# A change to a kernel

A Trainium2 kernel in Tile. Each change is traced through the code before it is run; then its result is given, and at the end why.

## The inputs

From the reference program:

~~~python
D_MODEL = 1024
BATCH = 1
SEQ = 1024
DEPTH = 1
MIX_WIDTH = D_MODEL
MLSTM_WIDTH = D_MODEL // 2
MLSTM_HEADS = 4
MLSTM_HEAD_DIM = MLSTM_WIDTH // MLSTM_HEADS
CHUNK = 64
CONV_WIDTH = 4
POOL_WIDTH = MIX_WIDTH - MLSTM_WIDTH
POOL_WINDOWS = (2, 4, 8, 16)
POOL_GROUP = POOL_WIDTH // len(POOL_WINDOWS)
N_IN = 4 * MLSTM_WIDTH + 2 * MLSTM_HEADS + POOL_WIDTH
MEM_LEN = 256
XATTN_HEADS = 4
XATTN_HEAD_DIM = D_MODEL // XATTN_HEADS
N_EXPERTS = 16
N_GROUPS = 4
EXPERTS_PER_GROUP = N_EXPERTS // N_GROUPS
TOP_K = 2
D_EXPERT = D_MODEL // 4
MOE_BLOCK = 128
DEEPNORM_ALPHA = (2 * DEPTH) ** 0.25
DEEPNORM_BETA = (8 * DEPTH) ** -0.25
LN_EPS = 1e-5
kernel_name = "hybrid_mlstm_pool_memxattn_groupmoe_deepnorm"
_drawn_inputs = setup_inputs
def setup_inputs(seed: int = 0) -> dict:
    key = jax.random.key(seed)
    ks = jax.random.split(key, 24)
    f32 = jnp.float32
    D, L_ = D_MODEL, DEPTH
    beta = DEEPNORM_BETA
    nrm = lambda k, shape, s: jax.random.normal(k, shape, f32) * s
    col_scale = jnp.asarray(np.concatenate([
        np.ones(2 * MLSTM_WIDTH), np.full(MLSTM_WIDTH, beta), np.ones(MLSTM_WIDTH + 2 * MLSTM_HEADS),
        np.full(POOL_WIDTH, beta)]).astype(np.float32))
    kv_scale = jnp.asarray(np.concatenate([np.ones(D), np.full(D, beta)]).astype(np.float32))
    return {
        "x": nrm(ks[0], (BATCH, SEQ, D), 1.0),
        "mem": nrm(ks[1], (BATCH, MEM_LEN, D), 1.0),
        "w_in": nrm(ks[2], (L_, D, N_IN), D ** -0.5) * col_scale,
        "b_i": nrm(ks[3], (L_, MLSTM_HEADS), 0.1),
        "b_f": jnp.linspace(3.0, 6.0, MLSTM_HEADS, dtype=f32)[None, :] + nrm(ks[4], (L_, MLSTM_HEADS), 0.1),
        "conv_qk": nrm(ks[5], (L_, CONV_WIDTH, 2 * MLSTM_WIDTH), CONV_WIDTH ** -0.5),
        "head_norm_g": 1.0 + nrm(ks[6], (L_, MLSTM_WIDTH), 0.05),
        "pool_w": nrm(ks[7], (L_, len(POOL_WINDOWS), POOL_GROUP, POOL_GROUP), POOL_GROUP ** -0.5),
        "pool_scale": 1.0 + nrm(ks[8], (L_, POOL_WIDTH), 0.1),
        "w_mix_out": nrm(ks[9], (L_, MIX_WIDTH, D), MIX_WIDTH ** -0.5 * beta),
        "ln_mix_g": 1.0 + nrm(ks[10], (L_, D), 0.05),
        "ln_mix_b": nrm(ks[11], (L_, D), 0.02),
        "w_xq": nrm(ks[12], (L_, D, D), D ** -0.5),
        "w_xkv": nrm(ks[13], (L_, D, 2 * D), D ** -0.5) * kv_scale,
        "w_xo": nrm(ks[14], (L_, D, D), D ** -0.5 * beta),
        "ln_x_g": 1.0 + nrm(ks[15], (L_, D), 0.05),
        "ln_x_b": nrm(ks[16], (L_, D), 0.02),
        "router_w": nrm(ks[17], (D, N_EXPERTS), D ** -0.5),
        "router_bias": nrm(ks[18], (N_EXPERTS,), 0.01),
        "w_gate": nrm(ks[19], (L_, N_EXPERTS, D, D_EXPERT), D ** -0.5 * beta),
        "w_up": nrm(ks[20], (L_, N_EXPERTS, D, D_EXPERT), D ** -0.5 * beta),
        "w_down": nrm(ks[21], (L_, N_EXPERTS, D_EXPERT, D), D_EXPERT ** -0.5 * beta),
        "ln_moe_g": 1.0 + nrm(ks[22], (L_, D), 0.05),
        "ln_moe_b": nrm(ks[23], (L_, D), 0.02),
    }
def setup_inputs(seed=0):
    import zlib
    import numpy as np
    out = dict(_drawn_inputs(seed))
    spreads = {}
    factors = {'b_i': 174.604,
     'head_norm_g': 4.965,
     'pool_scale': 2.95,
     'router_bias': 3.05,
     'ln_moe_b': 2.913}
    for name, (base, spread) in spreads.items():
        noise = np.random.default_rng([zlib.crc32(name.encode()), seed]).standard_normal(out[name].shape)
        drawn = base * np.exp(spread * noise) if base else spread * noise
        out[name] = __import__('jax').numpy.asarray(drawn.astype(out[name].dtype))
    for name, factor in factors.items():
        out[name] = (out[name] * factor).astype(out[name].dtype)
    return out
~~~

## The kernel

This version passes the check below. Parts that the changes do not touch are left out, as marked.

~~~python
import math
from contextlib import ExitStack
import concourse.bass as bass
import concourse.tile as tile
from concourse import mybir
from concourse.masks import make_identity
from concourse._compat import with_exitstack
F32 = mybir.dt.float32
F32R = mybir.dt.float32r
I32 = mybir.dt.int32
U32 = mybir.dt.uint32
AF = mybir.ActivationFunctionType
ALU = mybir.AluOpType
AX = mybir.AxisListType
P = 128
D = 1024
T = 1024
NT = T // P
NK = D // P
H = 4
M = 256
NE = 16
FE = 256
L = 128
NC = T // L
ALPHA = 2.0 ** 0.25
EPS = 1e-5
# ... lines 28 to 37 left out
def trunk_kernel(ctx: ExitStack, tc: tile.TileContext, a, out, dbg=None):
    nc = tc.nc
    vec, act, pool, pe, sp = nc.vector, nc.scalar, nc.gpsimd, nc.tensor, nc.sync
    const = ctx.enter_context(tc.tile_pool(name="const", bufs=1))
    slabs = ctx.enter_context(tc.tile_pool(name="slabs", bufs=NSLAB))
    work = ctx.enter_context(tc.tile_pool(name="work", bufs=NW4))
    lnp = ctx.enter_context(tc.tile_pool(name="lnp", bufs=1))
    tiny = ctx.enter_context(tc.tile_pool(name="tiny", bufs=2))
# ... lines 46 to 48 left out
    dram = ctx.enter_context(tc.tile_pool(name="dram", bufs=1, space=bass.MemoryType.DRAM))
    def slab_r(name):
        return slabs.tile([P, SLAB], F32R, tag="S", name=name)
    def slab_f(name):
        return slabs.tile([P, SLAB], F32, tag="S", name=name)
    def w4(name, dtype=F32):
        return work.tile([P, W4], dtype, tag="w4", name=name)
    def mm(name):
        return ps_mm.tile([P, 1024], F32, tag="mm", name=name)
    def sm(name):
        return ps_sm.tile([P, 512], F32, tag="sm", name=name)
    def split(hi, lo, src, sub=vec):
        act.activation(hi, src, AF.Copy)
        sub.tensor_tensor(lo, src, hi.bitcast(F32), op=ALU.subtract)
    def mm3(ps, lhi, llo, rhi, rlo, first, last):
# ... lines 64 to 70 stand in the diff
            b = zB_order[len(zB_w)]
            raw = w4(f"wbr{b}")
            sp.dma_start(raw[:, :1024], a["wB"][b])
# ... lines 74 to 86 stand in the diff
        xr = w4(f"xr{j}")
        sp.dma_start(xr[:, :T], a["xT"][j])
        wr = w4(f"war{j}")
        sp.dma_start(wr[:, :1032], a["wA"][j])
        s = slab_r(f"xs{j}")
        split(s[:, :1024], s[:, 1024:2048], xr[:, :T])
        xs.append(s)
        s = slab_r(f"was{j}")
        split(s[:, :1032], s[:, 1032:2064], wr[:, :1032])
        was.append(s)
    def xhi(j, lo, n):
        return xs[j][:, lo:lo + n]
    def xlo(j, lo, n):
        return xs[j][:, 1024 + lo:1024 + lo + n]
    ident = const.tile([P, P], F32, name="ident")
    make_identity(nc, ident)
    mhalf = const.tile([P, 4], F32, name="mhalf")
    pool.memset(mhalf, -0.5)
# ... lines 105 to 108 left out
    ii = w4("ii", I32)[:, :P]
# ... lines 110 to 118 left out
    tok1 = const.tile([P, NT], F32, name="tok1")
    vec.tensor_scalar(tok1, ii[:, :NT], 1.0, None, op0=ALU.add)
# ... lines 121 to 126 left out
    vec.tensor_tensor(pe16, pe16, ip, op=ALU.add)
    esel = const.tile([P, NE], F32, name="esel")
    vec.tensor_scalar(esel, iota16, pe16, None, op0=ALU.is_equal)
    rc16 = const.tile([P, 16], F32, name="rc16")
    vec.tensor_scalar(rc16, iota16, 1.0, None, op0=ALU.add)
# ... lines 132 to 134 left out
    gd = dram.tile([2, 32, L], F32, name="gd")
# ... lines 136 to 142 left out
    psc = const.tile([P, 4], F32, name="psc")
# ... lines 144 to 152 left out
    def va(c):
        return vs[c // 4][:, (c % 4) * 516:(c % 4 + 1) * 516].rearrange("p (h e) -> p h e", h=H)
# ... lines 155 to 159 left out
    def zA_mms(ps, t, j):
        for q in range(3):
            o = q * 344
            dst = ps[0][:, q * 512:q * 512 + 344] if q < 2 else ps[1][:, :344]
# ... lines 164 to 200 left out
    act.activation(afg, afg, AF.Exp, scale=-1.0)
    act.activation(lsp, afg, AF.Ln, bias=1.0)
    vec.scalar_tensor_tensor(lsp, fgt, 0.0, lsp, op0=ALU.min, op1=ALU.subtract)
    z32, bb, aa, cm = c32("z32"), c32("bb"), c32("aa"), c32("cm")
    vec.memset(z32, 0.0)
    vec.tensor_tensor_scan(bb, lsp, z32, 0.0, op0=ALU.add, op1=ALU.add)
    vec.tensor_tensor(aa, igt, bb, op=ALU.subtract)
    vec.tensor_tensor_scan(cm, aa, aa, -BIG, op0=ALU.max, op1=ALU.max)
    mrow_ps = sm("mrow_ps")
    pe.transpose(mrow_ps[:1, :32], cm[:, 127:128], ident[:32, :32])
    pe.transpose(mrow_ps[:1, 32:64], bb[:, 127:128], ident[:32, :32])
    mab = const.tile([1, 2, NC, H], F32, name="mab")
    vec.tensor_copy(mab[:, :, :, :].rearrange("p a c h -> p (a c h)"), mrow_ps[:1, :64])
    mch = const.tile([1, NC + 1, H], F32, name="mch")
    vec.memset(mch[:, 0, :], 0.0)
    for h in range(H):
        vec.tensor_tensor_scan(mch[:, 1:, h], mab[:, 0, :, h], mab[:, 1, :, h], 0.0, op0=ALU.max, op1=ALU.add)
    mpT = sm("mpT")
    pe.transpose(mpT[:32, :1], mch[:, :NC, :].rearrange("p c h -> p (c h)"), ident[:1, :1])
    mprev, gmx, ngl = c32("mprev", 1), c32("gmx"), c32("ngl", 1)
    vec.tensor_copy(mprev, mpT[:32, :1])
    vec.tensor_scalar(gmx, cm, mprev, None, op0=ALU.max)
    vec.tensor_scalar(ngl, gmx[:, 127:128], -1.0, None, op0=ALU.mult)
    emt, intr, wst, sot = c32("emt"), c32("intr"), c32("wst"), c32("sot", 1)
    vec.tensor_tensor(emt, bb, gmx, op=ALU.add)
    act.activation(intr, gmx, AF.Exp, bias=mprev, scale=-1.0)
    act.activation(emt, emt, AF.Exp, scale=-1.0)
    act.activation(wst, aa, AF.Exp, bias=ngl)
    act.activation(sot, mprev, AF.Exp, bias=ngl)
    sp.dma_start(gd[0], gmx)
    sp.dma_start(gd[1], intr)
    sp.dma_start(sod[0, :], sot)
    sob = const.tile([P, NC, H], F32, name="sob")
    sp.dma_start(sob[:, :, :].rearrange("p c h -> p (c h)"), sod[0, :].partition_broadcast(P))
    cT = sm("cT")
    for n, src in enumerate((aa, wst, emt)):
        pe.transpose(cT[:, n * 32:(n + 1) * 32], src, ident[:32, :32])
    acol = const.tile([P, NC, H], F32, name="acol")
    wcol = const.tile([P, NC, H], F32, name="wcol")
    ecol = const.tile([P, NC, H], F32, name="ecol")
    for n, dst in enumerate((acol, wcol)):
        vec.tensor_copy(dst[:, :, :].rearrange("p c h -> p (c h)"), cT[:, n * 32:(n + 1) * 32])
    vec.tensor_scalar(ecol[:, :, :].rearrange("p c h -> p (c h)"), cT[:, 64:96], math.sqrt(L), None, op0=ALU.mult)
    qs = [slab_f(f"qs{i}") for i in range(2)]
    ks = [slab_f(f"ks{i}") for i in range(2)]
    def qv(c):
# ... lines 247 to 254 stand in the diff
        pool.memset(zt[:, :3], 0.0)
        act.activation(zt[:, 3:1027], ps, AF.Copy)
        vec.tensor_scalar(cv[:, :1024], zt[:, 3:1027], cw[:, b, 3:4], None, op0=ALU.mult)
        for j in (2, 1, 0):
            vec.scalar_tensor_tensor(cv[:, :1024], zt[:, j:j + 1024], cw[:, b, j:j + 1], cv[:, :1024], op0=ALU.mult, op1=ALU.add)
        act.activation(zt[:, :1024], cv[:, :1024], AF.Sigmoid)
        dst = qs if b < 4 else ks
# ... lines 262 to 267 stand in the diff
        s = slab_r(name)
        split(s[:, :1024], s[:, 1024:2048], raw[:, :1024])
        return s
    def token_product(ps, xT_, w, j0=0, j1=NK):
        for j in range(j0, j1):
            for o in (0, 512):
                mm3(ps[:, o:o + 512], xT_[:, j * P:(j + 1) * P], xT_[:, 1024 + j * P:1024 + (j + 1) * P],
                    w[j][:, o:o + 512], w[j][:, 1024 + o:1024 + o + 512], j == 0, j == NK - 1)
    def transposed(src, name):
        ps = mm(f"tp_{name}")
        for j in range(NK):
            pe.transpose(ps[:, j * P:(j + 1) * P], src[:, j * P:(j + 1) * P], ident)
        return ps
    def transposed_parts(src, name):
        ps = transposed(src, name)
        s = slab_r(f"T_{name}")
        split(s[:, :1024], s[:, 1024:2048], ps[:, :])
        return s
    def paired(name):
        held = []
        def row(t):
            while len(held) <= t // 2:
                held.append(slab_f(f"{name}{len(held)}"))
            return held[t // 2][:, (t % 2) * 1024:(t % 2) * 1024 + 1024]
        return row
    def ln_load(g, b):
        gt, bt = lnp.tile([P, D], F32, tag="lg", name=g), lnp.tile([P, D], F32, tag="lb", name=b)
        sp.dma_start(gt, a[g].partition_broadcast(P))
        sp.dma_start(bt, a[b].partition_broadcast(P))
        return gt, bt
    def layer_norm(x, gb, name, mode):
        mv = tiny.tile([P, 2], F32, tag="mv", name=f"mv_{name}")
        sc = tiny.tile([P, 1], F32, tag="sc", name=f"sc_{name}")
        nb = tiny.tile([P, 1], F32, tag="nb", name=f"nb_{name}")
        if mode == "act":
            sq = slab_f(f"sq_{name}")[:, :D]
            act.activation(sq, x, AF.Copy, accum_out=mv[:, :1])
            vec.tensor_scalar(mv[:, :1], mv[:, :1], 1.0 / D, None, op0=ALU.mult)
            vec.tensor_scalar(nb, mv[:, :1], -1.0, None, op0=ALU.mult)
            act.activation(sq, x, AF.Square, bias=nb, accum_out=mv[:, 1:2])
            vec.tensor_scalar(sc, mv[:, 1:2], 1.0 / D, EPS, op0=ALU.mult, op1=ALU.add)
        else:
            st = tiny.tile([P, 2, 6], F32, tag="st", name=f"st_{name}")
            for k in range(2):
                vec.bn_stats(st[:, k, :], x[:, k * 512:k * 512 + 512])
            vec.bn_aggr(mv, st)
            vec.tensor_scalar(sc, mv[:, 1:2], EPS, None, op0=ALU.add)
        pool.tensor_tensor(sc, sc, mhalf[:, :1], op=ALU.pow)
        if mode == "vec":
            vec.scalar_tensor_tensor(x, x, mv[:, :1], gb[0], op0=ALU.subtract, op1=ALU.mult)
            vec.scalar_tensor_tensor(x, x, sc, gb[1], op0=ALU.mult, op1=ALU.add)
        else:
            vec.scalar_tensor_tensor(nb, mv[:, :1], -1.0, sc, op0=ALU.mult, op1=ALU.mult)
# ... lines 321 to 508 stand in the diff
        if len(wos) < 8:
            wos.append(weight(a["wxo"][len(wos)], f"wo{len(wos)}"))
    nxt = transposed_parts(x1(0), "x1_0")
    for t in range(NT):
        cur = nxt
        if t + 1 < NT:
            nxt = transposed_parts(x1(t + 1), f"x1_{t + 1}")
        else:
            wo_prep()
            wo_prep()
        ps = mm(f"sc{t}")
        token_product(ps, cur, As)
        nm = tiny.tile([P, 2, H], F32, tag="nm", name=f"nm{t}")
        vec.reduce_max(nm[:, 0, :], ps[:, :].rearrange("p (h m) -> p h m", h=H), axis=AX.X)
        vec.tensor_scalar(nm[:, 0, :], nm[:, 0, :], -1.0 / 16.0, None, op0=ALU.mult)
        pr = pr_(t)
        for h in range(H):
            act.activation(pr[:, h * M:(h + 1) * M], ps[:, h * M:(h + 1) * M], AF.Exp, bias=nm[:, 0, h:h + 1], scale=1.0 / 16.0,
                           accum_out=nm[:, 1, h:h + 1])
        vec.reciprocal(nm[:, 1, :], nm[:, 1, :])
        pr4 = pr.rearrange("p (h m) -> p h m", h=H)
        pool.tensor_tensor(pr4, pr4, nm[:, 1, :, None].to_broadcast([P, H, M]), op=ALU.mult)
    vws = []
    for h in range(H):
        for mc in range(2):
            wo_prep()
            ps = mm(f"vwp{h}_{mc}")
            for dc in range(2):
                b = 8 + 2 * h + dc
                for half in range(2):
                    o = half * 512
                    mm3(ps[:, o:o + 512], kvp(b, 0, mc * P, P), kvp(b, 1, mc * P, P),
                        wos[2 * h + dc][:, o:o + 512], wos[2 * h + dc][:, 1024 + o:1024 + o + 512], dc == 0, dc == 1)
            s = slab_r(f"vws{h}_{mc}")
            split(s[:, :1024], s[:, 1024:2048], ps[:, :])
            vws.append(s)
    gb2 = ln_load("g2", "b2")
    x2 = paired("x2s")
    lists_acc = const.tile([P, 2 * P], F32, name="lists_acc")
    cnt = const.tile([P, NE], F32, name="cnt")
    def tt(name, n, dtype=F32):
        tag = name.rstrip("0123456789")
        return (tiny if tag in ("rs", "ref", "rohs") else tiny1).tile([P, n], dtype, tag=tag, name=name)
    rawbuf, fetched = [], [0]
    experts = {}
    def expert(key, ev):
        src = a["wgu"][bass.ds(ev, 1), :, :].rearrange("o p f -> p (o f)")
# ... lines 556 to 564 left out
        def piece(q, sub=vec):
            raw = bufs[q // 2][:, (q % 2) * 1024:(q % 2 + 1) * 1024]
# ... lines 567 to 651 left out
        vec.scalar_tensor_tensor(cd, kk, float(NE), ef, op0=ALU.mult, op1=ALU.add)
# ... lines 653 to 691 left out
    def split_some(n, upto):
        while n > 0 and splits and order.index(splits[0][0]) <= upto:
            _, piece, done = splits.pop(0)
# ... lines 695 to 706 left out
        vec.tensor_scalar(off, src, 0.0, float(NONE), op0=ALU.is_equal, op1=ALU.mult)
        vec.scalar_tensor_tensor(dst, src, -1.0, off, op0=ALU.add, op1=ALU.add)
    first = {}
# ... lines 710 to 722 left out
        first.update(fc=fc, fe=fe, fei=fei, fcol=fcol)
# ... lines 724 to 733 left out
        first.update(bonus=bonus, bsel=bsel)
# ... lines 735 to 750 left out
        first.update(idx=ixe, gate=gce)
# ... lines 752 to 763 left out
        ps = b_turn(xb, name)
# ... lines 765 to 773 left out
        ps = sm(f"gup{name}")
# ... lines 775 to 782 left out
    def b_fold(hp, name):
        hT = tiny.tile([P, H * 129], F32R, tag="C", name=f"hbT{name}")
# ... lines 785 to 801 left out
    def block_down(wts, hT, ix, gc, name):
        yp = mm(f"yp{name}")
        b_out(yp, wts, hT)
# ... lines 805 to 808 left out
    def o_order():
        cps = routes[7]["more"][:, :NE]
        key, keyc, pos, kjnk = tt("key", NE), tt("keyc", 1), tt("pos", 1), tt("kjnk", NE)
        vec.scalar_tensor_tensor(key, cps, 16.0, first["bonus"], op0=ALU.mult, op1=ALU.add)
        vec.scalar_tensor_tensor(kjnk, key, 1.0, esel, op0=ALU.mult, op1=ALU.mult, accum_out=keyc)
        vec.tensor_scalar(kjnk, key, keyc, 0.0, op0=ALU.is_gt, op1=ALU.add, accum_out=pos)
        perm = const.tile([P, NE], F32, name="perm")
        vec.tensor_scalar(perm, iota16, pos, None, op0=ALU.is_equal)
        pbd = w4("pbd")[:, :P]
        vec.tensor_tensor(pbd.rearrange("p (k i) -> p k i", k=8), kmask[:, :, None].to_broadcast([P, 8, NE]),
                          perm[:, None, :].to_broadcast([P, 8, NE]), op=ALU.mult)
        cntp = const.tile([P, 1], F32, name="cntp")
        vec.scalar_tensor_tensor(kjnk, cps, 1.0, esel, op0=ALU.mult, op1=ALU.mult, accum_out=cntp)
        fin.update(perm=perm, pbd=pbd, cntp=cntp, lsum=w4("lsum"))
    def o_sum():
        vec.tensor_tensor(fin["lsum"][:, :2 * P], lists_acc, routes[7]["la"], op=ALU.add)
    def o_lists():
        fin["ips"] = sm("ips")
# ... lines 827 to 835 left out
        fin["gsl"] = const.tile([P, P], F32, name="gsl")
        vec.tensor_copy(fin["gsl"], fin["ips"][:, P:2 * P])
    def o_load():
        for i in order[NEARLY:]:
            add_expert(i, nc.values_load(fin["erow"][:, i:i + 1], engines=SPE, min_val=0, max_val=NE - 1))
    def col(i, k):
        if i < 2 and k == 0:
            return first["idx"][:, i:i + 1], first["gate"][:, i:i + 1]
        r = k * NE + i
        return fin["idx"][:, r:r + 1], fin["gsl"][:, r:r + 1]
# ... lines 846 to 855 stand in the diff
        S["T", t] = s = slab_r(f"T_p{t}")
        act.activation(s[:, :1024], S["tp", t], AF.Copy)
    def p_lo(t):
        s = S["T", t]
        vec.tensor_tensor(s[:, 1024:2048], S["tp", t], s[:, :1024].bitcast(F32), op=ALU.subtract)
    def xa(t, j):
        if j == 0:
            S["xa", t] = mm(f"xa{t}")
        token_product(S["xa", t], S["T", t], vws, j, j + 1)
    def n_sum(t):
        vec.scalar_tensor_tensor(x2(t), x1(t), ALPHA, S["xa", t], op0=ALU.mult, op1=ALU.add)
    def n_stats(t):
        S["ln", t] = mv, sc, nb = [tiny.tile([P, n], F32, tag=g, name=f"{g}_n2_{t}") for g, n in (("mv", 2), ("sc", 1), ("nb", 1))]
        st = tiny.tile([P, 2, 6], F32, tag="st", name=f"st_n2_{t}")
        for k in range(2):
            vec.bn_stats(st[:, k, :], x2(t)[:, k * 512:k * 512 + 512])
        vec.bn_aggr(mv, st)
        vec.tensor_scalar(sc, mv[:, 1:2], EPS, None, op0=ALU.add)
    def n_scale(t):
        sc = S["ln", t][1]
        pool.tensor_tensor(sc, sc, mhalf[:, :1], op=ALU.pow)
    def n_shift(t):
        mv, sc, nb = S["ln", t]
        vec.scalar_tensor_tensor(nb, mv[:, :1], -1.0, sc, op0=ALU.mult, op1=ALU.mult)
    def n_norm(t):
        mv, sc, nb = S["ln", t]
        act.activation(x2(t), x2(t), AF.Identity, bias=nb, scale=sc)
# ... lines 883 to 885 left out
        vec.tensor_tensor(x2(t), x2(t), gb2[1], op=ALU.add)
    def n_vec(t):
        mv, sc, nb = S["ln", t]
        vec.scalar_tensor_tensor(x2(t), x2(t), mv[:, :1], gb2[0], op0=ALU.subtract, op1=ALU.mult)
        vec.scalar_tensor_tensor(x2(t), x2(t), sc, gb2[1], op0=ALU.mult, op1=ALU.add)
    def x_store(t):
        sp.dma_start(xd[t * P:(t + 1) * P, :], x2(t))
    def a_scale(t):
        S["xal", t] = w4(f"xal{t}")
        act.activation(S["xal", t][:, :D], x2(t), AF.Copy, scale=ALPHA)
    def a_store(t):
        sp.dma_start(yd[t * P:(t + 1) * P, :], S["xal", t][:, :D])
    B0 = 15.0
    for t in range(NT):
        B = B0 * t
        end = B + B0
# ... lines 902 to 909 left out
        if t < 6:
# ... lines 911 to 914 left out
            x, lg, group, pick, gate, rank, place, late = (end + o for o in (10.6, 16.3, 18.1, 18.3, 21.3, 24.1, 24.6, 29.3))
        elif t == 6:
            at(end + 0.4, n_vec, t)
            x, lg, group, pick, gate, rank, place, late = (end + o for o in (6.0, 11.0, 12.8, 20.6, 20.7, 22.0, 22.2, 25.5))
        else:
            at(end + 0.4, n_vec, t)
            x, lg, group, pick, gate, rank, place, late = (end + o for o in (5.3, 7.8, 10.8, 11.0, 12.95, 12.9, 13.3, 16.0))
# ... lines 922 to 961 left out
    def e_split(k, eng):
        _, piece, done = first["pieces"][k]
# ... lines 964 to 973 left out
    for n, k in enumerate((4, 5, 10, 11)):
        at(E + 2.0 + 3.6 * n, e_split, k, pool)
    def eb_turn(n):
        S["xb", n] = b_turn(gathered[n], f"{n}")
    def eb_parts(n):
        S["xbT", n] = s = b_slot()
        split(s[:, :1024], s[:, 1024:2048], S["xb", n][:, :])
    def eb_hidden(n, j):
        if j == 0:
            S["gup", n] = mm(f"gup{n}")
        b_hidden(S["gup", n][:, :512], experts[f"{blocks[n][0]}"], S["xbT", n], j, j + 1)
    def eb_gate(n):
        S["hb", n] = hb = w4(f"hb{n}")
        act.activation(hb[:, :FE], S["gup", n][:, :FE], AF.Silu if n else AF.Sigmoid)
    def eb_act(n):
        hb, ps = S["hb", n], S["gup", n]
# ... lines 990 to 992 left out
    def eb_flip(n):
        b_flip(S["gup", n][:, 512:], S["hb", n])
    def eb_fold(n):
        S["hT", n] = b_fold(S["gup", n][:, 512:], f"{n}")
    def eb_out(n):
        S["yp", n] = mm(f"yp{n}")
        b_out(S["yp", n], experts[f"{blocks[n][0]}"], S["hT", n])
    def eb_store(n):
        b_store(S["yp", n], *col(*blocks[n]), f"{n}")
# ... lines 1002 to 1004 left out
    for j in range(NK):
        at(E + 0.15 + 0.65 * j, eb_hidden, 0, j)
        at(E + 6.5 + 0.85 * j, eb_hidden, 1, j)
    at(E + 5.8, eb_gate, 0)
    at(E + 10.6, eb_act, 0)
    at(E + 11.4, eb_flip, 0)
    at(E + 11.5, eb_fold, 0)
    at(E + 13.2, eb_out, 0)
    at(E + 15.9, eb_store, 0)
    at(E + 13.0, eb_gate, 1)
    at(E + 13.4, eb_act, 1)
    at(E + 16.1, eb_flip, 1)
# ... lines 1017 to 1025 stand in the diff
        perm, cntp, idx, gsl = fin["perm"], fin["cntp"], fin["idx"], fin["gsl"]
        pps = sm("pps")
        pe.matmul(pps[:NE, NE:NE + 1], perm[:NE, :], ip[:NE, :], start=True, stop=True)
        pe.matmul(pps[:NE, NE + 1:NE + 2], perm[:NE, :], cntp[:NE, :], start=True, stop=True)
        pcol = c16("pcol", 2)
        vec.tensor_copy(pcol, pps[:NE, NE:NE + 2])
        need, thr = c16("need", 8), c16("thr", 8)
        vec.tensor_scalar(thr, iota[:NE, :8], float(P), None, op0=ALU.mult)
        pool.memset(thr[:, :1], BIG)
        pool.affine_select(out=thr[:, 1:2], in_=thr[:, 1:2], pattern=[[0, 1]], compare_op=ALU.is_ge, fill=BIG, base=-NDOUBLE, channel_multiplier=1)
        vec.tensor_scalar(need, thr, pcol[:, 1:2], None, op0=ALU.is_lt)
        nrow, nscan, z8 = c16("nrow", 1), c16("nscan", 8), c16("z8", 8)
        vec.memset(z8, 0.0)
        vec.reduce_sum(nrow, need, axis=AX.X)
        vec.tensor_tensor_scan(nscan, need, z8, 0.0, op0=ALU.add, op1=ALU.add)
        xps = sm("xps")
# ... lines 1042 to 1047 left out
        vec.tensor_tensor(ohx, nscan[:, :, None].to_broadcast([NE, 8, NE]), it1[:, None, :].to_broadcast([NE, 8, NE]), op=ALU.is_equal)
# ... lines 1049 to 1052 left out
        lps = sm("lps")
# ... lines 1054 to 1063 left out
    for n in range(2, len(blocks)):
        i, k = blocks[n]
        last = not any(b[0] == i for b in blocks[n + 1:])
        wts = experts[f"{i}"]
        cur = parts
# ... lines 1069 to 1073 left out
        ahead = n if n < 4 else order.index(i) + 1
# ... lines 1075 to 1077 left out
        hT = block_turn(hb, f"{n}")
# ... lines 1079 to 1102 left out
    def z_op(op, t):
        y = ys[t]
        mv, sc, nb = z_tile(t)
        if op == "s":
            st = tiny.tile([P, 2, 6], F32, tag="st", name=f"st_n3_{t}")
# ... lines 1108 to 1144 left out
def kernel(**inputs):
# ... lines 1146 to 1181 left out
    aps = {n: nc.dram_tensor(f"in_{n}", v.shape, mybir.dt.from_np(v.dtype), kind="ExternalInput").ap() for n, v in arrays.items()}
# ... lines 1183 to 1187 left out
~~~

## The check

Each version is built for the chip and then run in the instruction-level simulator with its race detector on. The run must end, and the outputs must be finite and agree with the reference within bounds. A version can fail by a data race, a semaphore race, a deadlock, NaN or inf, wrong values, a read of memory that it has not written, or a refusal by the build. The simulator fills memory that was never written with NaN and refuses most reads of bytes that still belong to an earlier tile. Tile gives a tile its slot at its first write; tiles of one tag take their slots in the order in which the code first writes them, while other ready work may be reordered; a deadlock over slots is found when the kernel is built.

## Change 1, to the kernel above

~~~diff
--- before.py
+++ after.py
@@ -64,7 +64,7 @@
         pe.matmul(ps, lhi, rhi, start=first, stop=False)
         pe.matmul(ps, lhi, rlo, start=False, stop=False)
         pe.matmul(ps, llo, rhi, start=False, stop=last)
-    zB_order = [0, 4, 1, 5, 2, 6, 3, 7, 11, 10, 9, 8]
+    zB_order = [11, 0, 4, 1, 5, 10, 2, 6, 3, 7, 9, 8]
     zB_w = []
     def zB_prep():
         if len(zB_w) < len(zB_order):
@@ -74,13 +74,15 @@
             s = slab_r(f"wb{b}")
             split(s[:, :1024], s[:, 1024:2048], raw[:, :1024])
             zB_w.append(s)
+    def zB_part(ps, n, half, j):
+        s = zB_w[n]
+        mm3(ps[:, half * 512:half * 512 + 512], s[:, j * P:(j + 1) * P], s[:, 1024 + j * P:1024 + (j + 1) * P],
+            xhi(j, half * 512, 512), xlo(j, half * 512, 512), j == 0, j == NK - 1)
     def zB(n):
-        s = zB_w[n]
         ps = mm(f"zB{n}")
         for half in range(2):
             for j in range(NK):
-                mm3(ps[:, half * 512:half * 512 + 512], s[:, j * P:(j + 1) * P], s[:, 1024 + j * P:1024 + (j + 1) * P],
-                    xhi(j, half * 512, 512), xlo(j, half * 512, 512), j == 0, j == NK - 1)
+                zB_part(ps, n, half, j)
         return ps
     xs, was = [], []
     for j in range(NK):
@@ -247,8 +249,7 @@
         return qs[c // 4][:, :2048].rearrange("p (h t) -> p h t", h=H)[:, :, (c % 4) * P:(c % 4 + 1) * P]
     def kv(c):
         return ks[c // 4][:, :2048].rearrange("p (h t) -> p h t", h=H)[:, :, (c % 4) * P:(c % 4 + 1) * P]
-    for n in range(8):
-        zB_prep()
+    def qk_block(n):
         ps = zB(n)
         b = zB_order[n]
         zt, cv = w4(f"zt{b}"), w4(f"cv{b}")
@@ -262,6 +263,48 @@
         for half in range(2):
             pool.tensor_tensor(dst[half][:, (b % 4) * 512:(b % 4 + 1) * 512], zt[:, half * 512:half * 512 + 512],
                                cv[:, half * 512:half * 512 + 512], op=ALU.mult)
+    pwt = lnp.tile([P, D], F32, tag="lg", name="pwt")[:, :512].rearrange("p (g d) -> p g d", g=4)
+    sp.dma_start(pwt, a["pw"])
+    pms = [slab_f(f"pms{i}") for i in range(2)]
+    U = {}
+    def u_copy(g, ps):
+        U[g] = u, wa, wb = w4(f"u{g}"), w4(f"wa{g}"), w4(f"wb{g}")
+        for x in (u, wa, wb):
+            pool.memset(x[:, :16], 0.0)
+        act.activation(u[:, 16:1040], ps, AF.Copy)
+    def u_sums(g):
+        u, wa, wb = U[g]
+        cur, wn = u, (wa, wb)
+        for k in range(g + 1):
+            pool.tensor_tensor(wn[0][:, 16:1040], cur[:, 16:1040], cur[:, 16 - (1 << k):1040 - (1 << k)], op=ALU.add)
+            cur, wn = wn[0], wn[::-1]
+        U[g] = u, cur, wn[0]
+    def u_mean(g):
+        u, cur, pl = U[g]
+        w = 2 << g
+        vec.scalar_tensor_tensor(pl[:, :1024], cur[:, 16:1040], 1.0 / w, u[:, 16:1040], op0=ALU.mult, op1=ALU.subtract)
+        vec.tensor_tensor(cur[:, 16:16 + w], cur[:, 16:16 + w], rc16[:, :w], op=ALU.mult)
+        vec.tensor_tensor(pl[:, :w], cur[:, 16:16 + w], u[:, 16:16 + w], op=ALU.subtract)
+        U[g] = pl
+    def u_product(g, half):
+        pp = sm(f"pp{g}_{half}")
+        pe.matmul(pp, pwt[:, g, :], U[g][:, half * 512:half * 512 + 512], start=True, stop=True)
+        act.activation(pms[half][:, g * 512:g * 512 + 512], pp, AF.Copy, scale=psc[:, g:g + 1])
+    for n in range(10):
+        zB_prep()
+        if zB_order[n] < 8:
+            qk_block(n)
+        else:
+            g = zB_order[n] - 8
+            u_copy(g, zB(n))
+            u_sums(g)
+            u_mean(g)
+        for m, g in ((2, 3), (7, 2)):
+            if n == m:
+                for half in range(2):
+                    u_product(g, half)
+    zB_prep()
+    zB_prep()
     def weight(src, name):
         raw = w4(f"{name}r")
         sp.dma_start(raw[:, :1024], src)
@@ -321,188 +364,287 @@
             act.activation(x, x, AF.Identity, bias=nb, scale=sc)
             pool.tensor_tensor(x, x, gb[0], op=ALU.mult)
             pool.tensor_tensor(x, x, gb[1], op=ALU.add)
-    chunks = {}
     def v4(x):
         return x.rearrange("p (h t) -> p h t", h=H)
     def n_of(x, h):
         o = (h // 2) * 512 + (h % 2) * 129
         return x[:, o:o + 129]
-    def mlstm_1(c):
-        t1, t2 = w4(f"t1_{c}"), w4(f"t2_{c}")
-        chunks[c] = t1, t2
-        gb, kw, qi = t1[:, :512], t1[:, 512:1024], t2[:, :512]
-        sp.dma_start(gb, gd[0, 4 * c:4 * c + 4, :].rearrange("h t -> (h t)").partition_broadcast(P))
+    K = {}
+    def c_load(c):
+        K["t", c] = t1 = w4(f"t1_{c}")
+        sp.dma_start(t1[:, :512], gd[0, 4 * c:4 * c + 4, :].rearrange("h t -> (h t)").partition_broadcast(P))
+        if c in (1, 2):
+            if c == 1:
+                K["early"] = lnp.tile([P, D], F32, tag="lb", name="qi_early")
+            K["qi", c] = K["early"][:, (c - 1) * 512:c * 512]
+        elif c > 2:
+            K["qi", c] = w4(f"qi{c}")[:, :512]
+        if c > 0:
+            sp.dma_start(K["qi", c], gd[1, 4 * c:4 * c + 4, :].rearrange("h t -> (h t)").partition_broadcast(P))
+    def c_mask(c):
+        gb = K["t", c][:, :512]
         pool.affine_select(out=v4(gb), in_=v4(gb), pattern=[[0, H], [1, L]], compare_op=ALU.is_ge, fill=BIG, base=0, channel_multiplier=-1)
+    def c_inter(c):
         if c > 0:
-            sp.dma_start(qi, gd[1, 4 * c:4 * c + 4, :].rearrange("h t -> (h t)").partition_broadcast(P))
-            pool.tensor_tensor(v4(qi), v4(qi), qv(c), op=ALU.mult)
+            pool.tensor_tensor(v4(K["qi", c]), v4(K["qi", c]), qv(c), op=ALU.mult)
+    def c_exp(c):
+        gb = K["t", c][:, :512]
         for h in range(H):
             act.activation(gb[:, h * L:(h + 1) * L], gb[:, h * L:(h + 1) * L], AF.Exp, bias=acol[:, c, h:h + 1], scale=-1.0)
-        sps = sm(f"sps{c}")
+    def c_scores(c):
+        K["sps", c] = sps = sm(f"sps{c}")
         for h in range(H):
             pe.matmul(sps[:, h * L:(h + 1) * L], kv(c)[:, h, :], qv(c)[:, h, :], start=True, stop=True)
-        vec.tensor_tensor(gb, gb, sps, op=ALU.mult)
+    def c_weigh(c):
+        gb = K["t", c][:, :512]
+        vec.tensor_tensor(gb, gb, K["sps", c], op=ALU.mult)
+    def c_turn(c):
         if c < NC - 1:
-            kT = sm(f"kT{c}")
+            K["kT", c] = kT = sm(f"kT{c}")
             for h in range(H):
                 pe.transpose(kT[:, h * L:(h + 1) * L], kv(c)[:, h, :], ident)
-            vec.tensor_tensor(v4(kw), v4(kT[:, :]), wcol[:, c, :, None].to_broadcast([P, H, L]), op=ALU.mult)
-    def mlstm_2(c):
-        t1, t2 = chunks[c]
-        pt, kw, qi, hn = t1[:, :512], t1[:, 512:1024], t2[:, :512], t2[:, 512:1024]
-        nps = mm(f"nps{c}")
+    def c_keys(c):
+        if c < NC - 1:
+            vec.tensor_tensor(v4(K["t", c][:, 512:1024]), v4(K["kT", c][:, :]), wcol[:, c, :, None].to_broadcast([P, H, L]), op=ALU.mult)
+    def c_num(c):
+        K["nps", c] = nps = mm(f"nps{c}")
         for h in range(H):
-            pe.matmul(n_of(nps, h), pt[:, h * L:(h + 1) * L], va(c)[:, h, :], start=True, stop=c == 0)
+            pe.matmul(n_of(nps, h), K["t", c][:, h * L:(h + 1) * L], va(c)[:, h, :], start=True, stop=c == 0)
             if c > 0:
-                pe.matmul(n_of(nps, h), qi[:, h * L:(h + 1) * L], chunks["C"][:, h, :], start=False, stop=True)
+                pe.matmul(n_of(nps, h), K["qi", c][:, h * L:(h + 1) * L], K["C"][:, h, :], start=False, stop=True)
+    def c_up(c):
         if c < NC - 1:
-            ups = mm(f"ups{c}")
+            K["ups", c] = ups = mm(f"ups{c}")
             for h in range(H):
-                pe.matmul(n_of(ups, h), kw[:, h * L:(h + 1) * L], va(c)[:, h, :], start=True, stop=True)
-        den = nps[:, :].rearrange("p (a b) -> p a b", a=2)[:, :, 128:258:129]
-        dr = tiny.tile([P, H], F32, tag="dr", name=f"dr{c}")
+                pe.matmul(n_of(ups, h), K["t", c][:, 512 + h * L:512 + (h + 1) * L], va(c)[:, h, :], start=True, stop=True)
+    def c_abs(c):
+        den = K["nps", c][:, :].rearrange("p (a b) -> p a b", a=2)[:, :, 128:258:129]
+        K["dr", c] = dr = tiny.tile([P, H], F32, tag="dr", name=f"dr{c}")
         act.activation(dr[:, :].rearrange("p (a b) -> p a b", a=2), den, AF.Abs)
+    def c_stats(c):
+        nps, dr = K["nps", c], K["dr", c]
         hst = tiny.tile([P, H, 6], F32, tag="hst", name=f"hst{c}")
-        hmv = tiny.tile([P, H, 2], F32, tag="hmv", name=f"hmv{c}")
+        K["hmv", c] = hmv = tiny.tile([P, H, 2], F32, tag="hmv", name=f"hmv{c}")
+        K["hs", c] = hs = tiny.tile([P, 2, H], F32, tag="hs", name=f"hs{c}")
+        vec.tensor_tensor(dr, dr, ecol[:, c, :], op=ALU.max)
         for h in range(H):
             vec.bn_stats(hst[:, h, :], n_of(nps, h)[:, :128])
+        vec.reciprocal(dr, dr)
         for h in range(H):
             vec.bn_aggr(hmv[:, h, :], hst[:, h, :])
-        vec.tensor_tensor(dr, dr, ecol[:, c, :], op=ALU.max)
-        vec.reciprocal(dr, dr)
-        hs = tiny.tile([P, 2, H], F32, tag="hs", name=f"hs{c}")
         vec.tensor_tensor(hs[:, 1, :], dr, dr, op=ALU.mult)
         vec.tensor_tensor(hs[:, 1, :], hs[:, 1, :], hmv[:, :, 1], op=ALU.mult)
         vec.tensor_scalar(hs[:, 1, :], hs[:, 1, :], EPS, None, op0=ALU.add)
-        pool.tensor_tensor(hs[:, 1, :], hs[:, 1, :], mhalf, op=ALU.pow)
+    def c_pow(c):
+        pool.tensor_tensor(K["hs", c][:, 1, :], K["hs", c][:, 1, :], mhalf, op=ALU.pow)
+    def c_state(c):
         if c < NC - 1:
             cn = tiny.tile([P, H, 129], F32, tag="C", name=f"C{c}")
             for h in range(H):
                 if c == 0:
-                    vec.tensor_copy(cn[:, h, :], n_of(ups, h))
+                    vec.tensor_copy(cn[:, h, :], n_of(K["ups", c], h))
                 else:
-                    vec.scalar_tensor_tensor(cn[:, h, :], chunks["C"][:, h, :], sob[:, c, h:h + 1], n_of(ups, h), op0=ALU.mult, op1=ALU.add)
-            chunks["C"] = cn
-        vec.tensor_tensor(hs[:, 0, :], hs[:, 1, :], dr, op=ALU.mult)
-        vec.scalar_tensor_tensor(hs[:, 1, :], hmv[:, :, 0], -1.0, hs[:, 0, :], op0=ALU.mult, op1=ALU.mult)
+                    vec.scalar_tensor_tensor(cn[:, h, :], K["C"][:, h, :], sob[:, c, h:h + 1], n_of(K["ups", c], h), op0=ALU.mult, op1=ALU.add)
+            K["C"] = cn
+    def c_scale(c):
+        hs = K["hs", c]
+        vec.tensor_tensor(hs[:, 0, :], hs[:, 1, :], K["dr", c], op=ALU.mult)
+        vec.scalar_tensor_tensor(hs[:, 1, :], K["hmv", c][:, :, 0], -1.0, hs[:, 0, :], op0=ALU.mult, op1=ALU.mult)
+    def c_norm(c):
+        hn, hs = K["t", c][:, :512], K["hs", c]
         for h in range(H):
-            act.activation(hn[:, h * L:(h + 1) * L], n_of(nps, h)[:, :128], AF.Identity, bias=hs[:, 1, h:h + 1], scale=hs[:, 0, h:h + 1])
+            act.activation(hn[:, h * L:(h + 1) * L], n_of(K["nps", c], h)[:, :128], AF.Identity, bias=hs[:, 1, h:h + 1], scale=hs[:, 0, h:h + 1])
+    def c_gate(c):
+        hn = K["t", c][:, :512]
         pool.tensor_tensor(hn, hn, go(c), op=ALU.mult)
-    def mlstm_3(c):
-        hn = chunks.pop(c)[1][:, 512:1024]
-        hT = sm(f"hT{c}")
+    def c_flip(c):
+        K["hT", c] = hT = sm(f"hT{c}")
         for h in range(H):
-            pe.transpose(hT[:, h * L:(h + 1) * L], hn[:, h * L:(h + 1) * L], ident)
-        mx = slab_r(f"mx{c}")
-        split(mx[:, :512], mx[:, 1024:1536], hT[:, :])
-        pmv = pms[c // 4][:, :2048].rearrange("p (g t) -> p g t", g=4)[:, :, (c % 4) * P:(c % 4 + 1) * P]
-        split(v4(mx[:, 512:1024]), v4(mx[:, 1536:2048]), pmv)
-        return mx
-    pwt = w4("pwt")[:, :512].rearrange("p (g d) -> p g d", g=4)
-    sp.dma_start(pwt, a["pw"])
-    pms = [slab_f(f"pms{i}") for i in range(2)]
-    pooled = {}
-    def pool_product(g):
+            pe.transpose(hT[:, h * L:(h + 1) * L], K["t", c][:, h * L:(h + 1) * L], ident)
+    def c_mixed(c):
+        mx = K["mx", c]
+        split(mx[:, :512], mx[:, 1024:1536], K["hT", c][:, :])
+    def c_pooled(c, g0, g1):
+        if ("mx", c) not in K:
+            K["mx", c] = slab_r(f"mx{c}")
+        mx = K["mx", c]
+        pmv = pms[c // 4][:, :2048].rearrange("p (g t) -> p g t", g=4)[:, g0:g1, (c % 4) * P:(c % 4 + 1) * P]
+        hi, lo = (mx[:, o:o + 512].rearrange("p (g t) -> p g t", g=4)[:, g0:g1, :] for o in (512, 1536))
+        split(hi, lo, pmv)
+    x1 = paired("x1s")
+    wms, gb1 = [], []
+    def w_load(j):
+        K["wmr", j] = raw = w4(f"wm{j}r")
+        sp.dma_start(raw[:, :1024], a["wmix"][j])
+    def w_parts(j):
+        s = slab_r(f"wm{j}")
+        split(s[:, :1024], s[:, 1024:2048], K["wmr", j][:, :1024])
+        wms.append(s)
+    def m_norm_load():
+        gb1.extend(ln_load("g1", "b1"))
+    def m_load(t):
+        K["xt", t] = xt = w4(f"xt{t}")
+        sp.dma_start(xt[:, :D], a["x"][t * P:(t + 1) * P, :])
+    def m_part(t, j, first, last):
+        if first:
+            K["mp", t] = mm(f"mixp{t}")
+        ps, mx = K["mp", t], K["mx", t]
+        for o in (0, 512):
+            mm3(ps[:, o:o + 512], mx[:, j * P:(j + 1) * P], mx[:, 1024 + j * P:1024 + (j + 1) * P],
+                wms[j][:, o:o + 512], wms[j][:, 1024 + o:1024 + o + 512], first, last)
+    def m_sum(t):
+        vec.scalar_tensor_tensor(x1(t), K["xt", t][:, :D], ALPHA, K["mp", t], op0=ALU.mult, op1=ALU.add)
+    def ln_stats(x, name):
+        mv, sc, nb = [tiny.tile([P, n], F32, tag=g, name=f"{g}_{name}") for g, n in (("mv", 2), ("sc", 1), ("nb", 1))]
+        st = tiny.tile([P, 2, 6], F32, tag="st", name=f"st_{name}")
+        for k in range(2):
+            vec.bn_stats(st[:, k, :], x[:, k * 512:k * 512 + 512])
+        vec.bn_aggr(mv, st)
+        vec.tensor_scalar(sc, mv[:, 1:2], EPS, None, op0=ALU.add)
+        return mv, sc, nb
+    def ln_pow(sc):
+        pool.tensor_tensor(sc, sc, mhalf[:, :1], op=ALU.pow)
+    def ln_vec1(x, mv, gb):
+        vec.scalar_tensor_tensor(x, x, mv[:, :1], gb[0], op0=ALU.subtract, op1=ALU.mult)
+    def ln_vec2(x, sc, gb):
+        vec.scalar_tensor_tensor(x, x, sc, gb[1], op0=ALU.mult, op1=ALU.add)
+    def m_stats(t):
+        K["ln", t] = ln_stats(x1(t), f"n1_{t}")
+    agenda = []
+    def at(time, fn, *args):
+        agenda.append((time, len(agenda), fn, args))
+    def run_agenda():
+        with tc.manual_schedule():
+            for _, _, fn, args in sorted(agenda, key=lambda e: e[:2]):
+                fn(*args)
+        agenda.clear()
+    def zu(n, half, j):
+        if (half, j) == (0, 0):
+            K["zu", n] = mm(f"zB{n}")
+        zB_part(K["zu", n], n, half, j)
+    def zu_copy(n):
+        u_copy(zB_order[n] - 8, K["zu", n])
+    for j in range(NK):
+        at(0.65 * j, zu, 10, 0, j)
+        at(5.2 + 0.65 * j, zu, 10, 1, j)
+        at(11.8 + 0.65 * j, zu, 11, 0, j)
+        at(18.9 + 0.65 * j, zu, 11, 1, j)
+    for g, n, o in ((1, 10, 10.45), (0, 11, 26.9)):
+        at(o, zu_copy, n)
+        at(o + 0.2, u_sums, g)
+        at(o + (5.6 if g else 3.4), u_mean, g)
         for half in range(2):
-            pp = sm(f"pp{g}_{half}")
-            pe.matmul(pp, pwt[:, g, :], pooled[g][:, half * 512:half * 512 + 512], start=True, stop=True)
-            act.activation(pms[half][:, g * 512:g * 512 + 512], pp, AF.Copy, scale=psc[:, g:g + 1])
-    for g in (3, 2, 1, 0):
-        w = 2 << g
-        zB_prep()
-        ps = zB(11 - g)
-        u, wa, wb = w4(f"u{g}"), w4(f"wa{g}"), w4(f"wb{g}")
-        for x in (u, wa, wb):
-            pool.memset(x[:, :16], 0.0)
-        act.activation(u[:, 16:1040], ps, AF.Copy)
-        cur, wn = u, (wa, wb)
-        for k in range(g + 1):
-            pool.tensor_tensor(wn[0][:, 16:1040], cur[:, 16:1040], cur[:, 16 - (1 << k):1040 - (1 << k)], op=ALU.add)
-            cur, wn = wn[0], wn[::-1]
-        pl = wn[0]
-        vec.scalar_tensor_tensor(pl[:, :1024], cur[:, 16:1040], 1.0 / w, u[:, 16:1040], op0=ALU.mult, op1=ALU.subtract)
-        vec.tensor_tensor(cur[:, 16:16 + w], cur[:, 16:16 + w], rc16[:, :w], op=ALU.mult)
-        vec.tensor_tensor(pl[:, :w], cur[:, 16:16 + w], u[:, 16:16 + w], op=ALU.subtract)
-        pooled[g] = pl
-        if g < 3:
-            pool_product(g + 1)
-        if g == 2:
-            mlstm_1(0)
-        if g == 1:
-            mlstm_2(0)
-    gb1 = ln_load("g1", "b1")
-    x1 = paired("x1s")
-    wms = [weight(a["wmix"][j], f"wm{j}") for j in range(4)]
-    pool_product(0)
-    wms += [weight(a["wmix"][j], f"wm{j}") for j in range(4, NK)]
-    kvs, ms = [], []
-    wks = []
-    def kv_prep():
-        if len(ms) < 2:
-            q = len(ms)
-            ms.append(weight(a["memT"][:, q * 1024:(q + 1) * 1024], f"ms{q}"))
-        elif len(wks) < 16:
-            wks.append(weight(a["wkv"][len(wks)], f"wk{len(wks)}"))
-    prev = None
-    for i in range(NC + 1):
-        if prev is not None:
-            t = i - 1
-            xt = w4(f"xt{t}")
-            sp.dma_start(xt[:, :D], a["x"][t * P:(t + 1) * P, :])
-            ps = mm(f"mixp{t}")
-        nxt = mlstm_3(i) if i < NC else None
-        if i + 1 < NC:
-            mlstm_1(i + 1)
-        if prev is not None:
-            token_product(ps, prev, wms, 0, 4)
-        if i + 1 < NC:
-            mlstm_2(i + 1)
-        if i >= NC - 1:
-            kv_prep()
-            kv_prep()
-        if prev is not None:
-            token_product(ps, prev, wms, 4, 8)
-            xx = x1(t)
-            vec.scalar_tensor_tensor(xx, xt[:, :D], ALPHA, ps[:, :], op0=ALU.mult, op1=ALU.add)
-            layer_norm(xx, gb1, f"n1_{t}", "vec")
-            if dbg:
-                dbg("x1", t, xx)
-        prev = nxt
-    kvs += [slab_r(f"kvs{i}") for i in range(4)]
+            at(19.0 + 0.1 * half if g else 36.2 + 0.1 * half, u_product, g, half)
+    for j in range(NK):
+        at((14.0, 17.9, 18.0, 20.5, 21.5, 22.5, 23.5, 24.5)[j], w_load, j)
+        at(20.2 + 1.2 * j, w_parts, j)
+    at(37.0, m_norm_load)
+    MT = [31.0, 47.4]
+    while len(MT) < NC + 1:
+        MT.append(MT[-1] + 14.9)
+    for c in range(NC):
+        if c == 0:
+            q = dict(load=-6.0, mask=-3.0, exp=8.0, sps=10.45, kT=10.5, weigh=12.0, keys=12.1, num=15.0, up=15.1, st=16.35, state=17.2,
+                     pow=17.5, scale=18.3, norm=18.6, gate=20.0, flip=30.0, mixed=30.1, pooled=25.0)
+        elif c == 1:
+            q = dict(load=8.0, mask=11.0, exp=13.0, sps=18.6, kT=18.7, weigh=20.0, keys=20.1, num=27.0, up=27.1, st=28.3, state=29.5,
+                     pow=29.8, scale=30.6, norm=30.9, gate=32.5, flip=MT[0] + 9.2, mixed=MT[0] + 9.7, pooled=MT[0] + 8.0)
+        else:
+            A, B = (MT[c - 3] if c > 2 else 22.4), MT[c - 2]
+            q = dict(load=A - 3.0 if c > 2 else 20.0, mask=A + 3.5, exp=A + 5.0, sps=A + 7.9, kT=A + 8.0, weigh=A + 8.8, keys=A + 9.3,
+                     num=B + 2.6, up=B + 2.7, st=B + 5.45, state=B + 7.0, pow=B + 7.5, scale=B + 8.7, norm=B + 8.8, gate=B + 10.3,
+                     flip=MT[c - 1] + 9.2, mixed=MT[c - 1] + 9.7, pooled=MT[c - 1] + 5.0)
+        at(q["load"], c_load, c)
+        at(q["mask"], c_mask, c)
+        at(q["mask"] + 0.1, c_inter, c)
+        at(q["exp"], c_exp, c)
+        at(q["sps"], c_scores, c)
+        at(q["kT"], c_turn, c)
+        at(q["weigh"], c_weigh, c)
+        at(q["keys"], c_keys, c)
+        at(q["num"], c_num, c)
+        at(q["up"], c_up, c)
+        at(q["st"] - 0.1, c_abs, c)
+        at(q["st"], c_stats, c)
+        at(q["state"], c_state, c)
+        at(q["pow"], c_pow, c)
+        at(q["scale"], c_scale, c)
+        at(q["norm"], c_norm, c)
+        at(q["gate"], c_gate, c)
+        at(q["flip"], c_flip, c)
+        at(q["mixed"], c_mixed, c)
+        if c == 0:
+            at(q["pooled"], c_pooled, 0, 1, 4)
+            at(38.2, c_pooled, 0, 0, 1)
+        else:
+            at(q["pooled"], c_pooled, c, 0, 4)
+    for t in range(NT):
+        for n, o in enumerate((0.0, 1.3, 5.3, 6.6, 9.15, 10.9, 12.2, 13.5)):
+            j = (0, 1, 2, 3, 7, 6, 5, 4)[n]
+            at(MT[t] + o, m_part, t, j, n == 0, n == 7)
+        end = MT[t + 1]
+        at(MT[t] + 6.0, m_load, t)
+        at(end + 0.1, m_sum, t)
+        at(end + 0.2, m_stats, t)
+        at(end + 0.3, lambda t=t: ln_pow(K["ln", t][1]))
+        at(end + 0.4, lambda t=t: ln_vec1(x1(t), K["ln", t][0], gb1))
+        at(end + 0.5, lambda t=t: ln_vec2(x1(t), K["ln", t][1], gb1))
+    raws = {}
+    def p_load(key, src):
+        raws[key] = raw = w4(f"raw_{key}")
+        sp.dma_start(raw[:, :1024], src)
+    def p_split(key, dst, sub=vec):
+        s = slab_r(key)
+        split(s[:, :1024], s[:, 1024:2048], raws.pop(key)[:, :1024], sub)
+        dst.append(s)
+    def prep(time, key, src, dst, sub=vec, ahead=4.5):
+        at(time - ahead, p_load, key, src)
+        at(time, p_split, key, dst, sub)
+    ms, wks, wqs, kvs, As = [], [], [], [], []
     def kvp(b, part, lo, n):
+        while len(kvs) < 4:
+            kvs.append(slab_r(f"kvs{len(kvs)}"))
         o = (b % 4) * 512 + part * 256 + lo
         return kvs[b // 4][:, o:o + n]
-    As = [slab_r(f"As{j}") for j in range(NK)]
-    wqs = []
-    def wq_prep():
-        if len(wqs) < 8:
-            wqs.append(weight(a["wxqT"][len(wqs)], f"wq{len(wqs)}"))
     def kv_unit(b):
+        S["kv", b] = ps = sm(f"kvps{b}")
         s = wks[b]
-        ps = sm(f"kvps{b}")
         for j in range(NK):
             o = (j % 4) * 256
             mm3(ps[:, :M], s[:, j * P:(j + 1) * P], s[:, 1024 + j * P:1024 + (j + 1) * P],
                 ms[j // 4][:, o:o + M], ms[j // 4][:, 1024 + o:1024 + o + M], j == 0, j == NK - 1)
-        split(kvp(b, 0, 0, M), kvp(b, 1, 0, M), ps[:, :M])
+    def kv_split(b):
+        split(kvp(b, 0, 0, M), kvp(b, 1, 0, M), S["kv", b][:, :M])
+    def a_unit(h, j):
+        if j % 4 == 0:
+            S["aps", h] = mm(f"aps{h}_{j}")
+        ps = S["aps", h][:, (j % 4) * M:(j % 4 + 1) * M]
+        for dc in range(2):
+            b = 2 * h + dc
+            mm3(ps, wqs[b][:, j * P:(j + 1) * P], wqs[b][:, 1024 + j * P:1024 + (j + 1) * P],
+                kvp(b, 0, 0, M), kvp(b, 1, 0, M), dc == 0, dc == 1)
+    def a_split(h, j):
+        while len(As) < NK:
+            As.append(slab_r(f"As{len(As)}"))
+        ps = S["aps", h][:, (j % 4) * M:(j % 4 + 1) * M]
+        split(As[j][:, h * M:(h + 1) * M], As[j][:, 1024 + h * M:1024 + (h + 1) * M], ps)
+    S = {}
+    for q in range(2):
+        prep(MT[6] + 1.0 + 3.7 * q, f"ms{q}", a["memT"][:, q * 1024:(q + 1) * 1024], ms)
+    KV0 = MT[8]
+    A0 = KV0 + 2.6 * 16
     for b in range(16):
-        if len(wks) < 16:
-            kv_prep()
-        else:
-            wq_prep()
-        kv_unit(b)
+        prep(MT[6] + 8.4 + 3.7 * b if b < 6 else KV0 + 2.6 * (b - 6) + 1.0, f"wk{b}", a["wkv"][b], wks, pool if b > 6 and b % 2 else vec)
+        at(KV0 + 2.6 * b, kv_unit, b)
+        at(KV0 + 2.6 * b + 2.7, kv_split, b)
     for h in range(H):
-        wq_prep()
-        wq_prep()
+        for dc in range(2):
+            b = 2 * h + dc
+            prep(KV0 + 2.6 * (10 + b) + 1.0 if b < 4 else A0 + 5.2 * (h - 2) + 5.3 + 0.1 * dc, f"wq{b}", a["wxqT"][b], wqs, pool if dc else vec)
         for j in range(NK):
-            if j % 4 == 0:
-                pq = mm(f"aps{h}_{j}")
-            ps = pq[:, (j % 4) * M:(j % 4 + 1) * M]
-            for dc in range(2):
-                b = 2 * h + dc
-                mm3(ps, wqs[b][:, j * P:(j + 1) * P], wqs[b][:, 1024 + j * P:1024 + (j + 1) * P],
-                    kvp(b, 0, 0, M), kvp(b, 1, 0, M), dc == 0, dc == 1)
-            split(As[j][:, h * M:(h + 1) * M], As[j][:, 1024 + h * M:1024 + (h + 1) * M], ps)
+            at(A0 + 5.2 * h + 0.65 * j, a_unit, h, j)
+            at(A0 + 5.2 * h + 0.65 * j + 0.9, a_split, h, j)
+    run_agenda()
     pr_ = paired("pss")
     wos = []
     def wo_prep():
@@ -846,10 +988,6 @@
     blocks = [(0, 0), (1, 0), (0, 1), (1, 1)] + [(i, k) for i in order[2:] for k in range(2 if i < NDOUBLE else 1)]
     def o_gather():
         gathered.extend(block_gather(col(*blocks[n])[0]) for n in (2, 3))
-    agenda = []
-    def at(time, fn, *args):
-        agenda.append((time, len(agenda), fn, args))
-    S = {}
     def p_turn(t):
         S["tp", t] = transposed(pr_(t), f"p_{t}")
     def p_hi(t):
@@ -1017,9 +1155,7 @@
     at(E + 17.2, eb_fold, 1)
     at(E + 19.0, eb_out, 1)
     at(E + 21.8, eb_store, 1)
-    with tc.manual_schedule():
-        for _, _, fn, args in sorted(agenda, key=lambda e: e[:2]):
-            fn(*args)
+    run_agenda()
     def extra_blocks():
         def c16(name, n=NE, dtype=F32):
             return const.tile([NE, n], dtype, name=name)
~~~

### Trace

**1. The diff, hunk by hunk.**
- `zB_order` is reordered. Block 11 now comes first, block 10 sixth, and 9 and 8 last.
- `zB` is divided into `zB_part(ps, n, half, j)`, using the same operands.
- The q/k loop becomes `qk_block`. The pooling code becomes `u_copy`, `u_sums`, `u_mean` and `u_product`, and `pwt` moves from tag `w4` to `lnp` tag `lg`.
- The mLSTM chunks become `c_*` functions with state in `K`. `qi` for chunks 1 and 2 lives in an `lnp` tile with tag `lb`.
- The mix product, layer norm, key/value units and `As` become functions queued by `at(time, ...)` and emitted by `run_agenda()` in time order.
- `agenda`, `at` and `S` move earlier, and the late schedule calls `run_agenda()`.

**2. The order of zB.** `range(10)` visits 11, 0, 4, 1, 5, 10, 2, 6, 3, 7. Blocks of 8 and above go to pooling with g = b - 8, so g = 3 at n = 0 and g = 2 at n = 5. The products run at n = 2 for g 3 and at n = 7 for g 2. The `zB_prep()` calls up to there also load 9 and 8, which are n = 10 and 11. `zu_copy(10)` gives g = 1 and `zu_copy(11)` gives g = 0, matching `for g, n, o in ((1, 10, ...), (0, 11, ...))`. Each `zB_w[n]` exists before its use.

**3. Pooling buffers.** For g = 1, `u_sums` writes wa and then wb, leaving cur = wb and pl = wa. For g = 0, cur = wa and pl = wb. `u_mean` at o + 5.6 or o + 3.4 follows the sums at o + 0.2. The products are at 19.0 and 36.2, after means at 16.05 and 30.3. The 16 left columns are zeroed by `pool.memset(x[:, :16], 0.0)`. `mm3(..., j == 0, j == NK - 1)` opens each half separately. One half is 512 fp32, which is one bank, so the groups do not clear each other's bits.

**4. The lnp reuse.** Is `pwt` gone before `gb1` takes `lg`? Its last reader is `u_product(0, 1)` at 36.3, and `m_norm_load` is at 37.0. `qi_early` is last read by `c_num(2)` at MT[0] + 2.6 = 33.6, before `lb` is retaken at 37.0. Both close.

**5. Chunk order by numbers.**
- Chunk 0 runs load -6, mask -3, exp 8, scores 10.45, weigh 12, num 15, up 15.1, abs 16.25, stats 16.35, state 17.2, pow 17.5, scale 18.3, norm 18.6, gate 20, pooled 25, flip 30, mixed 30.1. `K["mx", 0]` is created at 25, before `c_mixed`.
- Chunk 1 reads state C0 at 27.0, and `c_state(1)` replaces it at 29.5.
- Chunk 2 reads C1 at 33.6.
- Chunk 7 has A = MT[4] and B = MT[5]. It flips at MT[6] + 9.2, before `m_part(7)` at MT[7].
- `c_norm` overwrites the first 512 columns of t1 after `c_num` has read the weights there.

The order holds.

**6. The mix product.** The last weight split is at 20.2 + 8.4 = 28.6, before 31.0. For t = 0, j = 4 (pool group 0) is multiplied at 44.5 and written at 38.2. Group 0's columns are 512:640 and 1536:1664, which `m_part` reads as `j*P` and `1024 + j*P`. First and last follow n, so the j order 0, 1, 2, 3, 7, 6, 5, 4 is harmless. `m_sum` comes at end + 0.1, after the last part.

**7. Slots.** The `w4` count at 14.0 is t1_0, t1_1, u1, wa1, wb1, wm0r, that is six. Around 28.0 a strict count gives t1_0, t1_1, t1_2, wm7r, u0, wa0, wb0, t1_3, qi3, that is nine. `NW4` is in the lines left out. If the slots are fewer, the waiting writes are released by the weight splits on ScalarE and VectorE, by the flip of t1_0 on TensorE and by `u_mean(0)` on VectorE, none of which needs the waiting `c_load(3)`. No cycle shows. In steady state the count at MT[i] is three t1, two qi and one xt.

For `mm`, at 15.1 the live tiles are zu 11, nps0 and ups0, three in all. The bank count is also left out. For `sm`, pp1 at 19.0 may wait for sps1, which `c_weigh(1)` on VectorE frees without needing pp1. No deadlock is shown.

**8. Key/value units.** KV0 = MT[8]. `wk{b}` for b = 6 splits at KV0 + 1.0 and its unit is at KV0 + 15.6. The wk splits are in ascending b, so `wks` appends in order. `ms` is ready at MT[6] + 4.7. `kv_split(b)` at +2.7 comes after `kv_unit(b + 1)` at +2.6, but the key is `S["kv", b]`, one per b, so each split reads its own tile. Block 15 is split at KV0 + 41.7, after A0 = KV0 + 41.6. `a_unit(0, j)` needs only blocks 0 and 1. This closes because the key carries the index.

**9. The same question for `As`.** `a_unit` has
`if j % 4 == 0: S["aps", h] = mm(f"aps{h}_{j}")`
and `a_split` has
`ps = S["aps", h][:, (j % 4) * M:(j % 4 + 1) * M]`.
The key carries h only, while each h uses two tiles, for j 0..3 and j 4..7. With h = 0, times after A0 are:
- units 0 at 0, 1 at 0.65, 2 at 1.3, 3 at 1.95, 4 at 2.6;
- splits 0 at 0.9, 1 at 1.55, 2 at 2.2, 3 at 2.85.

Is unit 4 emitted before split 3? Yes, 2.6 is below 2.85, and `run_agenda` sorts by time and calls each function then. Unit 4 replaces `S["aps", 0]` with aps0_4. Split 3 therefore takes columns 768:1024 of aps0_4.

**10. Who wrote those columns?** At that point only unit 4 has written aps0_4, into columns 0:256. Columns 768:1024 belong to unit 7, emitted at 4.55. Tile derives dependencies in the emitted order, so nothing makes split 3 wait for unit 7. The product for j = 3 in aps0_0 is never read. Split 3 reads PSUM that this tile has not written. The banks were used by earlier `mm` tiles, such as mixp tiles, so the bytes belong to an earlier tile. The clearing of bits by unit 4's first matmul does not write data: the Trainium skill's PSUM page says only bits are cleared and unwritten bytes keep old data. The same happens for h = 1, 2, 3. Split 7 at 5.45 uses h's second tile correctly, since the next h has another key.

**11. The remaining places.** The `wq` splits for h = 2 are at A0 + 5.3 and for h = 3 at A0 + 10.5, before their units at A0 + 10.4 and A0 + 15.6. GpSimd splits read `raw` and the hi part in SBUF only, never PSUM. `S = {}` stands before `run_agenda()`, and its later keys do not collide. The late schedule reuses the cleared `agenda`.

**12. Weighing.** The order, chunk and lnp questions close, and the slot question shows no cycle in the printed lines. The overwritten `S["aps", h]` is certain on every schedule, because the wrong tile is chosen while the code is traced. The forecast is a refused read in `a_split(0, 3)` of columns that aps0_4 has not written and that still hold an earlier tile's data. Should those bytes be let through, `As[3]` would be wrong for every head.

Verdict before the run: it reads memory that it has not written, or goes out of bounds (chance of passing: 4 in 100).

### Result

The version read memory that it had not written, or went out of bounds.

~~~text
RuntimeError: Attempt to read data for psum tensor aps0_4_3498 (id: 104) accessed memory that's potentially conflicting with
  - mixp6_2762 (line 57, id: 84)
~~~

## Trying a fix

Steps 9 and 10 found this fault: aps0_4 is the tile that replaced aps0_0 under `S["aps", h]`, and mixp6 is the earlier `mm` tile whose bytes still lie in the columns that split 3 reads. The key must also name the half of j.

~~~diff
--- before.py
+++ after.py
@@ -618,6 +618,6 @@
     def a_unit(h, j):
         if j % 4 == 0:
-            S["aps", h] = mm(f"aps{h}_{j}")
-        ps = S["aps", h][:, (j % 4) * M:(j % 4 + 1) * M]
+            S["aps", h, j // 4] = mm(f"aps{h}_{j}")
+        ps = S["aps", h, j // 4][:, (j % 4) * M:(j % 4 + 1) * M]
         for dc in range(2):
             b = 2 * h + dc
@@ -627,5 +627,5 @@
         while len(As) < NK:
             As.append(slab_r(f"As{len(As)}"))
-        ps = S["aps", h][:, (j % 4) * M:(j % 4 + 1) * M]
+        ps = S["aps", h, j // 4][:, (j % 4) * M:(j % 4 + 1) * M]
         split(As[j][:, h * M:(h + 1) * M], As[j][:, 1024 + h * M:1024 + (h + 1) * M], ps)
     S = {}
~~~

Each split now reads the tile of its own unit, for all four heads. aps0_0 stays live until split 3 at 2.85, past the first write of aps0_4 at 2.6, so two `mm` slots are needed if unit 4 is not to wait for split 3; the mix phase already held mixp, nps and ups together. No tile or byte is added. The remaining risk is a race or wrong values that the stopped run had not reached, since only the outputs at the end show those. Passing is likely. Chance of passing: 86 in 100.

The patched version passed the check.

The run confirms that keys naming the half clear the fault; it was not run on a chip. The patch cures it, adds no wait beyond the true reads and gives up nothing of the change. "The key must also name the half of j" is too strong: a split offset below 0.65 would put split 3 ahead of unit 4. "Only the outputs at the end show those" is false of a race, which the race detector reports.

## Why change 1 failed

The deciding rule comes from the code: a Python lookup binds when the function is called, so the queue's time order chooses the tile. Before the change, unit and split stood in one loop body and shared the local `ps`. The refusal is a rule of the check. A chip would be harmed: unit 4 writes columns 0:256, in the tile's first bank, and split 3 reads 768:1024, in its second. The Trainium skill's PSUM page says a first matmul clears bits of its own bank only, and never data, so stale values would enter `As[3]` (not run).

The trace in hindsight. The forecast was right. Step 9 decided it, by setting 2.6 against 2.85 under a key that carries only h; step 10 carried it to the unwritten columns and named mixp tiles as possible earlier owners, which the message confirms. Both steps hold when recounted. Step 7 rested on left-out lines for `NW4` and the PSUM buffer counts; the patched version's pass settles its slot questions for the build, since the patch touches only the `aps` keys. The trace named no second fault, and the patched version's run showed none.

To carry over. When loops are turned into functions queued by time that share a dictionary, check for each key whether a later producer call stores a new tile under it before the last reader of the old tile is called.
